# A change to a kernel

A Trainium2 kernel in raw Bass. Each change is traced through the code before it is run; then its result is given, and at the end why.

## The inputs

From the reference program:

~~~python
D_MODEL = 1024
BATCH = 1
SEQ = 1024
DEPTH = 2
GRID_W = 64
CTX_LEN = 256
EPS = 1e-6
NEG = -1e30
Q_BLOCK = 128
ROPE_DIM = 64
ROPE_THETA = 10000.0
A_HEADS = 8
A_KV_HEADS = 2
A_HEAD_DIM = ROPE_DIM
A_WINDOW = 128
B_HEADS = 4
B_HEAD_DIM = ROPE_DIM
C_HEADS = 4
C_Q_RANK = 256
C_KV_RANK = 128
C_NOPE_DIM = 128
C_ROPE_DIM = ROPE_DIM
C_V_DIM = 128
D_HEADS = 8
D_HEAD_DIM = 64
D_WIN_ROWS = 8
D_WIN_COLS = 16
MIX_EVEN = A_HEADS * A_HEAD_DIM + B_HEADS * 2 * B_HEAD_DIM
MIX_ODD = C_HEADS * C_V_DIM + D_HEADS * D_HEAD_DIM
EVEN_SPLITS = (A_HEADS * A_HEAD_DIM, A_KV_HEADS * A_HEAD_DIM, A_KV_HEADS * A_HEAD_DIM, B_HEADS * 2 * B_HEAD_DIM, B_HEADS * 2 * B_HEAD_DIM, B_HEADS * 2 * B_HEAD_DIM, MIX_EVEN)
ODD_SPLITS = (C_Q_RANK, C_KV_RANK, C_ROPE_DIM, D_HEADS * D_HEAD_DIM, D_HEADS * D_HEAD_DIM, D_HEADS * D_HEAD_DIM, MIX_ODD)
IN_EVEN = sum(EVEN_SPLITS)
IN_ODD = sum(ODD_SPLITS)
DEPTH_2 = 1
PLE_DIM = 256
HEAD_DIM = 64
ATTN_WIDTH = D_MODEL // 2
SSM_GROUP = 16
def setup_inputs(seed=0):
    out = dict(first_inputs(seed))
    for name, value in second_inputs(seed + 1).items():
        if name != "x":
            out[name + "_2"] = value
    return out
def setup_inputs(seed=0):
    import zlib
    import numpy as np
    out = dict(_drawn_inputs(seed))
    spreads = {}
    factors = {'ev_norm_g': 8.0,
     'ev_b_ada': 3.395,
     'ev_a_sink': 8.0,
     'ev_b_lambda': 8.0,
     'ev_b_subln_g': 8.0,
     'od_norm_g': 8.0,
     'od_b_ada': 4.978,
     'od_c_q_norm_g': 8.0,
     'od_c_kv_norm_g': 8.0,
     'od_d_rpb': 8.0,
     'final_norm_g': 3.056,
     'mix_norm_2': 8.0,
     'q_norm_2': 8.0,
     'k_norm_2': 8.0,
     'lambda_re_2': 64.0,
     'lambda_im_2': 55.016,
     'log_dt_2': 57.976,
     'b_re_2': 64.0,
     'b_im_2': 64.0,
     'c_re_2': 64.0,
     'c_im_2': 64.0,
     'b_glu_2': 40.836,
     'ple_norm_2': 64.0,
     'p_2': 2.893,
     'w_ple_gate_2': 4.329,
     'w_ple_proj_2': 2.895}
    for name, (base, spread) in spreads.items():
        noise = np.random.default_rng([zlib.crc32(name.encode()), seed]).standard_normal(out[name].shape)
        drawn = base * np.exp(spread * noise) if base else spread * noise
        out[name] = jnp.asarray(drawn.astype(out[name].dtype))
    for name, factor in factors.items():
        out[name] = (out[name] * factor).astype(out[name].dtype)
    return out
~~~

## The kernel

This version passes the check below. Parts that the changes do not touch are left out, as marked.

~~~python
import math
from contextlib import ExitStack
import numpy as np
import concourse.bass as bass
from concourse import mybir
F32 = mybir.dt.float32
ACT = mybir.ActivationFunctionType
ALU = mybir.AluOpType
AX_X = mybir.AxisListType.X
P = 128
D = 1024
KC = D // P
S = 1024
L = 256
NT = S // P
NTC = (S + L) // P
EPS = 1e-6
MASKED = -3e30
HD = 64
# ... lines 20 to 26 left out
def shape_constants():
# ... lines 28 to 37 left out
    window = np.where(np.abs(np.arange(384)[None] - P - p) <= 128, 0.0, MASKED)
    delta = p - (np.arange(1024)[None] - 7 * P)
    mult = dilated_multiplicity(delta)
    dilated = np.where(mult > 0, np.log(np.maximum(mult, 1.0)) * HD ** 0.5, MASKED)
# ... lines 42 to 83 left out
def build(nc, io, out):
    x, ctx_in = io["x"][0], io["ctx"][0]
    ctx = ExitStack()
    with ctx:
        def sb(name, n, dt=F32):
            return ctx.enter_context(nc.sbuf_tensor(name, [P, n], dt))
        def sem(name):
            return ctx.enter_context(nc.semaphore(name))
# ... lines 92 to 107 left out
        RQ = sb("RQ", 16384)
        RW = sb("RW", 2 * 4096)
        RP = sb("RP", 7168)
        RX = sb("RX", 3 * 1024)
        RS = sb("RS", 4 * 512)
# ... lines 113 to 115 left out
        cos_t = sb("cos_t", NT * 64)
        sin_t = sb("sin_t", NT * 64)
        RM = sb("RM", 1024)
        gate = sb("gate", 2 * D)
        small = sb("small", 344)
        YR = sb("YR", 2 * 512)
        hT3 = hT[:, :].rearrange("p (k t) -> p k t", k=KC)
        def q_view(at, *shape):
            n = int(np.prod(shape))
            v = RQ[:, at:at + n]
# ... lines 126 to 128 left out
        psum = ctx.enter_context(nc.psum_tensor("psum", [P, 8, 512], F32))
# ... lines 130 to 148 left out
        s_xs = [sem(f"x_tile{i}_stored") for i in range(4)]
        s_sq = sem("square_sums_ready")
        s_var = sem("variance_ready")
        s_rstd = sem("rstd_ready")
# ... lines 153 to 159 stand in the diff
        s_rope = sem("column_rotations_loaded")
        s_raw = sem("rpb_rows_loaded")
# ... lines 162 to 166 left out
        s_ot = sem("pair_outputs_copied")
# ... lines 168 to 185 left out
        s_gstore = [sem(f"block2_gate{i}_stored") for i in range(3)]
# ... lines 187 to 193 left out
        s_final = [sem(f"final_rows{i}_stored") for i in range(4)]
# ... lines 195 to 234 left out
        def new_weights(src, k, ncols, slot=None):
# ... lines 236 to 244 left out
        def w_buf(n):
            w = weights[n]
            o, home = (w["slot"] % 2 * 4096, RW) if w["slot"] < 2 else ((w["slot"] - 2) * 4096, RQ)
# ... lines 248 to 254 left out
        def plan_ada_chunk(a):
            j = len(a["w"]) + (0 if a["part"] == "cols" else 4)
            step = {"n": None, "fill": None, "turned": []}
            if len(a["w"]) < a["chunks"]:
                first = a["layer"] == 0 and a["part"] == "cols"
# ... lines 260 to 275 left out
        def plan_groups(tiles, gain, modulated, by_columns=False):
# ... lines 277 to 279 left out
                g = {"tiles": tiles[at:at + n], "first": xn_count[0] + at, "after": None, "gain": gain, "mod": modulated,
                     "j": 1 if tiles[at] >= NT else 0, "by_columns": by_columns, "fills": [None] * KC, "planned": 0, "side": None}
# ... lines 282 to 299 left out
            r = {"kind": "norm", "tiles": [{"t": t, "x": new_x(), "rq": new_rms(), "xn": xn_count[0] + i}
                                           for i, t in enumerate(tiles)], "groups": gs, "jobs": jobs}
# ... lines 302 to 306 left out
        def plan_proj(src, k, ncols, kind, tiles, dst, side="dve", turns=0, lhs=None, gain=None, y=None, turned_by=None,
                      back=False, hooks=None, jobs={}, needs={}):
            n = new_weights(src, k, ncols)
            r = {"kind": kind, "w": n, "dst": dst, "turns": turns, "lhs": lhs or "h", "gain": gain, "y": y, "tiles": [],
                 "back": back}
# ... lines 312 to 325 left out
                r["tiles"].append(j)
# ... lines 327 to 347 left out
        def plan_crossed(srcs, dsts, columns, rows_at, first_at):
# ... lines 349 to 354 left out
            for i, n in enumerate(ws):
                for b in range(2):
                    block = [w_buf(n)[:, :, 256 * b + P * j:256 * b + P * j + P] for j in range(2)]
# ... lines 358 to 366 left out
        def plan_seven(kind, src, tiles, dst, plain, pieces, sums_at, first_at, y=None, gain=None, back=False, turned_by=None):
# ... lines 368 to 370 left out
            r = {"kind": kind, "w": n, "dst": dst, "turns": turns, "lhs": "h", "gain": gain, "y": y, "tiles": [], "back": back,
                 "plain": [], "seven": [], "slab": new_slab(n, pieces), "first_at": first_at}
# ... lines 373 to 383 left out
                r["tiles"].append(j)
# ... lines 385 to 395 left out
                r["tiles"] += [a, b]
# ... lines 397 to 405 left out
        def plan_direct(src, k, blocks, ntok, dst, rhs="h"):
            n = new_weights(src, k, src.shape[2])
            r = {"kind": "direct", "w": n, "dst": dst, "rhs": rhs, "fills": []}
            for b, c0 in enumerate(blocks):
                for t0 in range(0, ntok, 512):
                    m = main.new("act" if len(r["fills"]) % 2 else "dve")
# ... lines 412 to 428 stand in the diff
                tiles = [(lane, P * j, kt) for j, kt in enumerate(u["key_tiles"]) for lane in range(2)]
                if kind == "latent":
                    tiles.sort()
                if kind == "diff":
                    tiles = [x for x in tiles if x[0] == 0]
                cuts = list(range(len(tiles) % 4 if kind == "diff" else 0, len(tiles), 4))
                cuts = ([0] if cuts[0] else []) + cuts + [len(tiles)] if cuts else [0, len(tiles)]
                n = len(cuts) - 1
                for c in range(n):
# ... lines 438 to 442 left out
                    else:
                        ch["f"] = turn.new("act" if c % 2 or (n == 3 and c == 2) or kind == "diff" else "dve")
# ... lines 445 to 456 left out
            if kind == "diff":
# ... lines 458 to 495 left out
            r = {"kind": kind, "w": ws, "yT": yT, "src": src, "dst": dst, "tiles": [], "groups": gs, "gated_here": False,
                 "jobs": planned([(place, gs[g], n) for place, g, n in schedule]), "pairs_out": [],
                 "slabs": [new_slab(n, p) for n, p in zip(ws, pieces)]}
            for i, t in enumerate(tiles):
                r["tiles"].append({"t": t, "m": [None, None], "x": new_x(), "xn": xn_count[0] + i, "rq": None, "rq2": None, "at": i,
                                   "turned": None})
            def turn_later(i):
                r["tiles"][i]["turned"] = [turn.new("dve"), turn.new("act")]
# ... lines 504 to 510 left out
                pair = {"at": p, "tiles": r["tiles"][2 * p:2 * p + 2], "quads": [None, None]}
                r["pairs_out"].append(pair)
                for name in ("rq", "rq2") if kind == "final" else ("rq",):
                    for j in pair["tiles"]:
# ... lines 515 to 520 left out
                        for i, j in enumerate(pair["tiles"]):
# ... lines 522 to 534 left out
        stages = []
        with_ctx, tokens = list(range(NTC)), list(range(NT))
        ada_w = io["ev_w_ada"][0]
        even_cols, even_rows = plan_ada(ada_w, 0, "cols", True), plan_ada(ada_w, 0, "rows", True)
        odd_cols, odd_rows = [plan_ada(io["od_w_ada"][0], 1, part, False) for part in ("cols", "rows")]
# ... lines 540 to 547 left out
        def plan_first(src, tiles, dst):
# ... lines 549 to 552 left out
            r["tiles"] = [{"t": t, "m": main.new("dve"), "hook": None, "jobs": jobs.get(t, []), "now": now.get(t, []),
                           "needs": {4: gs[1], 8: gs[2]}.get(t)} for t in tiles]
            for j in r["tiles"]:
# ... lines 556 to 558 left out
                    r["tiles"][i]["f"] = turn.new("act")
                    r["tiles"][i]["st"] = new_stage(r["tiles"][i]["f"])
                if j["t"] >= 4:
                    number_turns(j["jobs"])
            weights[n]["last"] = r["tiles"][-1]["m"]
# ... lines 564 to 570 left out
        def full_pieces(k0, w):
            return [{"at": at, "k0": k0 + at, "w": min(512, w - at), "add": None} for at in range(0, w, 512)]
        def short_first(k0, w):
            cuts = [0] + list(range(w % 512, w + 1, 512))
            return [{"at": a, "k0": k0 + a, "w": b - a, "add": None} for a, b in zip(cuts, cuts[1:]) if b > a]
        def banded_pieces(t, mask):
            lo, hi = max(t - 1, 0), min(t + 2, NT)
            local = [{"at": 0, "k0": lo * P, "w": (hi - lo) * P, "add": mask(t, lo, hi)}] if t < NT else []
# ... lines 579 to 593 stand in the diff
                              RP[:, 0:4096], RQ[:, 15360:15616], turned_by="act")
                   for j, (kind, dst_j) in enumerate((("rope", qbT), ("rope", kbT), ("copy", vb)))]
        pairs = []
# ... lines 597 to 607 stand in the diff
        gate_homes = RP[:, 2048:6144], RP[:, 6144:6400]
        stages += [plan_seven("gate", kview(we[:, 2304 + 512 * j:2816 + 512 * j]), with_ctx, yT[:, 4 * j:4 * j + 4, :],
                              (2, 0)[j], pieces[j], *gate_homes, (y_even, 512 * j), gain=(None, "subln")[j]) for j in range(2)]
        first_group = [((4, 1), 0, 2), ((5, 0), 0, 2), ((5, 1), 0, 2), ((6, 0), 0, 2)]
        def out_sums_at(y):
            def at(p):
                v = hT3[:, :, S:S + L] if p == 1 else y[:, :, 256 * (p - 2):256 * (p - 1)]
# ... lines 615 to 617 left out
        out_pieces = [[RQ[:, 10240 + 1024 * i:11264 + 1024 * i] for i in range(3)], [RQ[:, 13312 + 1024 * i:14336 + 1024 * i] for i in range(3)]]
# ... lines 619 to 624 left out
        qnT, knT, vm, kpT = q_view(0, 4, 1024), q_view(4096, 4, 1280), q_view(9216, 10, 512), RQ[:, 14336:15616]
        qpT = RX[:, 0:2048].rearrange("p (a b) -> p a b", a=2)
# ... lines 627 to 634 left out
        stages.append(plan_direct(kview(wqb), 2, [192 * h for h in range(4)], S, qnT, rhs="cq"))
        stages.append(plan_proj(kview(wqb), 2, 768, "rope_part", tokens, qpT, turns=2, lhs="cq"))
        stages.append(plan_direct(kview(wkvb), 1, [256 * h for h in range(4)], S + L, knT, rhs="ckv"))
        stages.append(plan_proj(kview(wkvb), 1, 1024, "copy", with_ctx, vm, side="act", lhs="ckv"))
# ... lines 639 to 645 stand in the diff
                                      for a in range(2)]],
                              "v": vm, "vc": [256 * hp, 256 * hp + 128], "y": 256 * hp, "to": y_odd[t * P:(t + 1) * P, 0:512]})
        att_latent = plan_pairs("latent", pairs, 192 ** -0.5, [odd_rows])
        stages.append(att_latent)
        qdT, kdT, vd = q_view(0, 4, 1024), q_view(4096, 4, 1280), q_view(9216, 10, 512)
        columns = [[RQ[:, 9216 + 1024 * i:10240 + 1024 * i] for i in range(4)],
                   [RQ[:, 13312 + 1024 * i:14336 + 1024 * i] for i in range(3)] + [RP[:, 6144:7168]]]
# ... lines 653 to 658 left out
        bias_tables = [[RX[:, 0:896], RX[:, 896:1792]], [RX[:, 1792:2688], RS[:, 1024:1920]]]
        def grid_bias(lane, hp):
            def table(t, lo, hi):
                b = bias_tables[hp % 2][lane]
                return b[:, 384:640] if t == 0 else b[:, 640:896] if t == NT - 1 else b[:, 0:384]
            return table
        pairs = []
# ... lines 666 to 672 stand in the diff
                              "to": y_odd[:, 512 + 128 * hp:640 + 128 * hp].rearrange("(t p) c -> p t c", p=P)})
        att_grid = plan_pairs("grid", pairs, HD ** -0.5)
        stages.append(att_grid)
        yT2 = q_view(0, 8, 1024)
        pieces = [[RQ[:, c:c + 1024] for c in cs] for cs in ((8192, 9216, 11264), (12288, 13312, 14336))]
        stages += [plan_seven("gate", kview(wo[:, 1984 + 512 * j:2496 + 512 * j]), tokens, yT2[:, 4 * j:4 * j + 4, :],
                              (2, 0)[j], pieces[j], *gate_homes, (y_odd, 512 * j), back=True) for j in range(2)]
        out_pieces = [[RQ[:, c:c + 1024] for c in cs] for cs in ((8192, 9216, 11264), (12288, 13312, 14336))]
# ... lines 681 to 689 left out
        u_ssm = RQ[:, 0:4096].rearrange("p (g s c) -> p g s c", g=32, s=8)
        stages += [prep,
# ... lines 692 to 695 left out
                   ] + [plan_seven(kind, kview(w2[:, c:c + 512]), ts, dst_j, 0, homes[j % 2], RP[:, 0:4096], YR[:, 0:256],
# ... lines 697 to 700 left out
        pairs = []
        for t in tokens:
            for hp in range(4):
                w, m0 = (t + 1) * P, (7 - t) * P
# ... lines 705 to 716 stand in the diff
        def plan_gate():
            n = len(ssm["gates"])
# ... lines 719 to 736 left out
        def product_turned(i):
            return RQ[:, 4096 + 1024 * (i % 4):5120 + 1024 * (i % 4)].rearrange("p (k t) -> p k t", k=KC)
        def last_sums_at(p):
            at = [gate[:, 512 * i:512 * i + 512] for i in range(4)] if p % 2 else [RM[:, 0:512], RM[:, 512:1024], cos_t[:, :], sin_t[:, :]]
# ... lines 741 to 747 left out
        ple = {"kind": "ple", "w": [], "tiles": [], "pairs_ple": [], "slabs": [], "order": []}
        for j in range(2):
            n = new_weights(kview(io["w_ple_gate_2"][0][:, 512 * j:512 * j + 512]), KC, 512)
            ple["w"].append(n)
            ple["slabs"].append(new_slab(n, [RQ[:, c:c + 1024] for c in ((7168, 8192, 9216), (13312, 14336, 15360))[j]]))
        turns_ple = planned([((0, 0), gs[1], 2), ((1, 0), gs[1], 2), ((0, 1), gs[1], 2), ((1, 1), gs[1], 2)])
        ple["tiles"] = [{"t": t, "x": new_x(), "fg": [None, None], "fp": [None, None], "jobs": [[], []]} for t in tokens]
        for p in range(4):
            pair = {"at": p, "tiles": ple["tiles"][2 * p:2 * p + 2], "quads": [None, None]}
# ... lines 757 to 761 left out
                    for i, j in enumerate(pair["tiles"]):
# ... lines 763 to 770 left out
                        pair["tiles"][i]["fp"][c] = main.new("dve")
# ... lines 772 to 775 left out
        block = ctx.enter_context(nc.Block())
        def xn_slot(i):
            return RP[:, (i % 7) * 1024:(i % 7 + 1) * 1024]
        def x_slot(i):
            if i % 4 < 3:
                return RX[:, (i % 4) * 1024:(i % 4 + 1) * 1024]
            if i < out_even["tiles"][0]["x"]:
                return gate[:, 0:1024]
            if i in [j["x"] for j in out_odd["tiles"]]:
                return RQ[:, 15360:16384]
            return YR[:, 0:1024]
# ... lines 787 to 795 left out
        def pair_slot(st, u, lane):
            kind = st["kind"]
            i = 2 * (u["at"] % (2 if kind == "latent" else 3)) + lane
            if kind in ("window", "grid"):
                return RP[:, 848 * i:848 * i + 848]
            return RP[:, 1280 * i:1280 * i + 1280] if i < 4 else RX[:, 1280 * (i - 4):1280 * (i - 3)]
        bada_row = [RX[:, 2048:3072], RM[:, 0:1024]]
# ... lines 803 to 805 left out
        p_nat = RQ[:, 8192:10240].rearrange("p (t c) -> p t c", t=8)
        w_proj = RQ[:, 10240:12288].rearrange("p (k c) -> p k c", k=2)
        pT = [RQ[:, 3072:4096], RQ[:, 12288:13312]]
        PAIRS = HALVES + ("diff", "latent")
        PROJ = ("rope", "kv_window", "copy", "gate", "latent_in", "rope_part", "qknorm", "ssm_in")
        y_stage_of = [j["st"] for s in stages if s["kind"] == "gate" for j in s["tiles"]]
        def stored_until(stage):
            n = [0, 0, 0, 0]
            for s in stages:
                if s["kind"] in ("gated", "final", "plain"):
                    for j in s["tiles"]:
                        n[j["x"] % 4] += 16
# ... lines 818 to 832 stand in the diff
        row_m = RM[:, 0:1024]
        bank_o = psum[:, 7, :]
        def pair_turned(c):
# ... lines 836 to 845 stand in the diff
                return hT3[:, k, t0:t0 + n], src
            o = hT3[:, k, 0:S].rearrange("p (b r c) -> p r b c", b=8, r=16)[:, t0 // 64:(t0 + n) // 64]
# ... lines 848 to 850 left out
        endw = [RQ[:, 4096 + 2048 * i:6144 + 2048 * i].rearrange("p (r s c) -> p r s c", r=16, s=8) for i in range(2)]
        end_turned = RP[:, 0:4096].rearrange("p (r j n) -> p r j n", r=16, j=2)
        ca = [v.rearrange("p (r t c) -> p r t c", r=16, t=9) for v in (RQ[:, 8192:10496], RP[:, 4096:6400])]
        d_diag = RQ[:, 10496:11008].rearrange("p (g c) -> p g c", g=32)
        toeplitz_rows = RQ[0:16, 4096:8192].rearrange("p (g c) -> p g c", g=32)
        rot_made = [RP[:, 2048 * i:2048 * i + 2048].rearrange("p (r m) -> p r m", r=16) for i in range(2)]
        uT = RQ[:, 4096:8192].rearrange("p (g m) -> p g m", g=32)
        endT = RQ[:, 12288:16384].rearrange("p (r j n) -> p r j n", r=16, j=2)
        rot = [RQ[:, 8192 + 2048 * i:10240 + 2048 * i].rearrange("p (r m) -> p r m", r=16) for i in range(2)]
        vst = [v.rearrange("p (r m) -> p r m", r=16) for v in (RX[:, 0:2048], RP[:, 4096:6144])]
        xst = [RQ[:, 12288 + 2048 * i:14336 + 2048 * i].rearrange("p (r m) -> p r m", r=16) for i in range(2)]
        locT = RP[:, 0:4096].rearrange("p (g c) -> p g c", g=32)
        ca8 = [RQ[:, 2048 * i:2048 * i + 2048].rearrange("p (r c) -> p r c", r=16) for i in range(2)]
        y_loc = RQ[:, 8192:12288].rearrange("p (s c) -> p s c", s=8)
        glT = RQ[:, 4096:8192].rearrange("p (k t) -> p k t", k=4)
        wglu = RX[:, 0:2048].rearrange("p (k c) -> p k c", k=4)
        b_glu = RM[:, 512:1024]
        def glu_slot(i):
            return RQ[:, 12288 + 512 * (i % 2):12800 + 512 * (i % 2)]
        def y_tile(i):
            return RQ[:, 1024 * (i % 3):1024 * (i % 3) + 1024]
        def gate_tile(i):
            return RQ[:, 13312 + 1024 * (i % 3):14336 + 1024 * (i % 3)]
        cT = RS[:, 0:512].rearrange("p (j r c) -> p j r c", j=2, r=16)
        bb = RS[:, 512:1024].rearrange("p (j r c) -> p j r c", j=2, r=16)
        bnat = YR[:, 0:512].rearrange("p (j r c) -> p j r c", j=2, r=16)
        pw = gate[:, 0:288].rearrange("p (j r t) -> p j r t", j=2, r=16)
        pwr = gate[:, 288:544].rearrange("p (j r s) -> p j r s", j=2, r=16)
        cnat = sin_t[:, 0:512].rearrange("p (j h n) -> p j h n", j=2, h=2)
        sp16 = [cos_t[:, 16 * i:16 + 16 * i] for i in range(32)]
        phases = [(gate[:, 1568 + 32 * i:1584 + 32 * i], gate[:, 1584 + 32 * i:1600 + 32 * i]) for i in range(7)]
        lre, lim, ldt = sp16[0], sp16[1], sp16[2]
        rtmp = RX[:, 0:2304]
        last_dil = att_dil["pairs"][-1]
# ... lines 885 to 909 left out
                j = ple["tiles"][i]
# ... lines 911 to 914 left out
                sp.wait_ge(s_final[r], 32 * len(range(r, len(ple["tiles"]), 4)))
        @block.gpsimd
        def _(gp):
# ... lines 918 to 931 left out
                    turn.wait_full(gp, out_mix["tiles"][i - 3]["turned"][1])
# ... lines 933 to 937 left out
            def load_ssm_parameters():
# ... lines 939 to 947 left out
                par(RQ[:, 10496:11008], io["d_skip_2"][0].rearrange("(a n) -> a n", a=1).broadcast_to([P, 512]))
                for two in range(2):
                    q = slice(64 * two, 64 * two + 64)
# ... lines 951 to 957 stand in the diff
                k = st["kind"]
                if k == "norm":
                    for j in st["tiles"]:
# ... lines 961 to 965 left out
                        load_x(j, x[t * P:(t + 1) * P, :] if t < NT else ctx_in[(t - NT) * P:(t - NT + 1) * P, :])
# ... lines 967 to 977 left out
                elif k == "ssm_prep":
# ... lines 979 to 981 left out
                    gp.dma_start(out_weights[0], RQ[:, 8192:10496]).then_inc(s_kept[1], 16)
# ... lines 983 to 987 left out
                elif k in PAIRS:
# ... lines 989 to 991 left out
                    if k == "dilated":
                        gp.wait_ge(s_xn, out_odd["tiles"][-1]["xn"] + 1)
                        gp.dma_start(mask_dilated, io["k_mask_dilated"]).then_inc(s_mask, 16)
                    def load_rpb(hp):
# ... lines 996 to 1002 left out
                    def build_tables(hp):
                        gp.wait_ge(s_raw, 256 * (hp + 1))
                        if hp >= 2:
                            main.wait_drained(gp, ps[8 * (hp - 2) + 7]["pieces"][-1]["m"][1])
                        gp.wait_ge(s_table, table_step(gp.tensor_scalar(rpb_rows, rpb_rows, HD ** 0.5, None, ALU.mult)))
                        m3 = mask_grid.rearrange("p (b r c) -> p b r c", b=3, r=16)
                        m1 = mask_rows.rearrange("p (r c) -> p r c", r=16)
                        for lane in range(2):
                            rows = rpb_rows[:, 384 * lane:384 * lane + 384].rearrange("p (r b c) -> p b r c", r=16, b=3)
                            o = bias_tables[hp % 2][lane].rearrange("p (b r c) -> p b r c", b=7, r=16)
                            n = table_step(gp.tensor_tensor(o[:, 0:3], rows, m3, ALU.add))
                            for i, blocks in ((3, (1, 2)), (5, (0, 1))):
                                for j, b in enumerate(blocks):
# ... lines 1016 to 1018 left out
                    def sink_columns(u):
# ... lines 1020 to 1025 left out
                        gp.tensor_scalar(slots[:, 2 * (u["at"] % 3):2 * (u["at"] % 3) + 2, u["w"]],
                                         sink[:, 2 * u["hp"]:2 * u["hp"] + 2], 1.0, None, ALU.mult).then_inc(s_sink, 1)
# ... lines 1028 to 1036 left out
                    if k == "window":
                        for u in ps[:2]:
                            sink_columns(u)
                    late = 2 if k == "window" else 0
                    for at in range(len(ps) + late):
                        if k == "window" and at + 2 < len(ps):
                            sink_columns(ps[at + 2])
                        if at < late or not ps[at - late]["last"]:
                            continue
# ... lines 1046 to 1052 stand in the diff
                        else:
# ... lines 1054 to 1064 stand in the diff
                    for j in st["tiles"]:
                        g = y_loaded[0]
                        y_loaded[0] += 1
# ... lines 1068 to 1074 left out
                elif k in ("gated", "final", "plain"):
# ... lines 1076 to 1078 left out
                    def src_of(j):
                        t = j["t"]
                        if st["src"] is not None:
                            return st["src"][t * P:(t + 1) * P, :]
                        return x[t * P:(t + 1) * P, :] if t < NT else ctx_in[(t - NT) * P:(t - NT + 1) * P, :]
# ... lines 1084 to 1090 left out
                    ts = st["tiles"]
# ... lines 1092 to 1106 left out
                elif k == "ssm":
# ... lines 1108 to 1111 left out
                    gp.dma_start(RQ[:, 12288:16384], end_weights).then_inc(s_endT, 16)
                    gp.dma_start(RQ[:, 8192:12288], rotations).then_inc(s_rotated, 16)
# ... lines 1114 to 1134 left out
                    load_y_and_gate(out_mix["tiles"][0])
                    gp.dma_start(p_nat, io["p_2"][0, 0].rearrange("(t p) c -> p t c", p=P)).then_inc(s_p, 16)
                    store_gate(st["gates"][12])
                    for j in out_mix["tiles"][1:3]:
# ... lines 1139 to 1143 left out
                    ts = st["tiles"]
                    for i, j in enumerate(ts):
                        if i < 4:
                            gp.wait_ge(s_xn, out_mix["tiles"][4 + i]["xn"] + 1)
# ... lines 1148 to 1151 left out
        def _(pe):
# ... lines 1153 to 1161 left out
            def turn_groups(jobs):
                for g, k in jobs:
                    if k == 0:
                        pe.wait_ge(s_xn, g["first"] + len(g["tiles"]))
                    f = g["fills"][k]
                    turn.wait_free(pe, f)
                    for i in range(len(g["tiles"])):
# ... lines 1169 to 1305 left out
                for j in st["tiles"][:4]:
# ... lines 1307 to 1313 left out
                for j in st["tiles"]:
# ... lines 1315 to 1323 left out
                        turn_stage(st, st["tiles"][i])
# ... lines 1325 to 1333 left out
            for si, st in enumerate(stages):
# ... lines 1335 to 1342 left out
                    unturned = (st, st["tiles"][-1])
# ... lines 1344 to 1347 left out
                    ts = st["tiles"]
# ... lines 1349 to 1354 left out
                                last = pe.transpose(turn.bank(f)[:, b * P:(b + 1) * P], y_tile(j["at"])[:, c0:c0 + P], ident[:, :])
# ... lines 1356 to 1376 left out
                                    for j in pair["tiles"]:
# ... lines 1378 to 1382 left out
                            for i, j in enumerate(pair["tiles"]):
# ... lines 1384 to 1460 left out
                        pending.append((turn, st["tiles"][-3]["f"]))
# ... lines 1462 to 1489 left out
                        fs = [(main, st["tiles"][-1]["m"])]
# ... lines 1491 to 1494 left out
                elif k in PAIRS:
# ... lines 1496 to 1518 left out
                        for i, (lane, at, _) in enumerate(ch["tiles"]):
# ... lines 1520 to 1522 left out
                    def pair_values(u, chunks):
                        settle(copied)
                        pe.wait_ge(s_ot, u["g"])
                        n_last = len(u["key_tiles"]) - 1
                        for ch in u["turns"][chunks]:
                            ch["ring"].wait_drained(pe, ch["f"])
                            for i, (lane, at, kt) in enumerate(ch["tiles"]):
                                p_t = pair_turned(ch["c"])[:, i * P:(i + 1) * P]
                                vc = u["vc"][lane]
                                first, final = at == 0, at == n_last * P
# ... lines 1533 to 1690 left out
                                for j in pair["tiles"][::-1]:
# ... lines 1692 to 1694 left out
                            for j in pair["tiles"]:
# ... lines 1696 to 1865 left out
        def _(dve):
# ... lines 1867 to 1923 left out
                    n = len(g["tiles"]) * P
# ... lines 1925 to 2010 left out
            def gated_y(st, j, g):
# ... lines 2012 to 2016 left out
                else:
                    dve.wait_ge(s_rstd, att_diff["pairs"][-1]["rq"] + 1)
# ... lines 2019 to 2112 left out
                    for j in pair["tiles"]:
# ... lines 2114 to 2118 left out
                        for j in pair["tiles"]:
# ... lines 2120 to 2123 left out
                    for j in pair["tiles"]:
# ... lines 2125 to 2135 left out
                    a, b = pair["tiles"]
# ... lines 2137 to 2141 left out
                            for i, j in enumerate(pair["tiles"]):
# ... lines 2143 to 2181 left out
                    for j in pair["tiles"]:
# ... lines 2183 to 2230 left out
            for si, st in enumerate(stages):
                k = st["kind"]
                if k == "norm":
                    for j in st["tiles"][:4]:
# ... lines 2235 to 2247 left out
                    for j in st["tiles"][4:8]:
# ... lines 2249 to 2260 left out
                        drained(turn, dve.tensor_copy(product_turned(j["at"])[:, 0:4, :].rearrange("p k t -> p (k t)"), turn.bank(f)), f)
                    out_pairs(st, product, product_out)
                elif k == "crossed":
# ... lines 2264 to 2269 left out
                    for b in (1, 3):
                        f = st["context"][b]
                        main.wait_full(dve, f)
                        drained(main, dve.tensor_copy(st["dst"][1][:, b, S:S + L], main.bank(f)[:, 0:L]), f)
# ... lines 2274 to 2289 left out
                    for j in st["tiles"]:
# ... lines 2291 to 2302 left out
                            norm_tile(first_norm["tiles"][8])
# ... lines 2304 to 2306 left out
                            norm_tile(first_norm["tiles"][9])
                elif k in PROJ:
# ... lines 2309 to 2392 left out
                    if k == "ssm_in":
                        first = stages[si + 1]
# ... lines 2395 to 2404 left out
                elif k in PAIRS:
# ... lines 2406 to 2415 left out
                    def minima(u, lane, c):
# ... lines 2417 to 2419 left out
                        if k == "grid" and u["first"] and c == 0:
                            dve.wait_ge(s_tables, u["hp"] + 1)
# ... lines 2422 to 2428 left out
                        if add is None:
# ... lines 2430 to 2433 left out
                        elif k == "window":
                            start = sink[:, 2 * u["hp"] + lane:2 * u["hp"] + lane + 1]
# ... lines 2436 to 2449 left out
                            n = len(ch["tiles"]) * P
                            drained(ring, dve.tensor_copy(pair_turned(ch["c"])[:, 0:n], ring.bank(ch["f"])[:, 0:n]), ch["f"])
                    def divide(u):
# ... lines 2453 to 2461 left out
                        if k != "diff":
# ... lines 2463 to 2465 left out
                        p0, p1 = pair_slot(st, u, 0)[:, 0:u["w"]], pair_slot(st, u, 1)[:, 0:u["w"]]
                        sig(stt(p0, p1, mix[:, at:at + 1], p0, ALU.mult, ALU.add), s_mix)
# ... lines 2468 to 2491 stand in the diff
                        for c in range(len(u["pieces"])):
                            for lane in (1, 0):
                                minima(u, lane, c)
                    if k == "diff":
# ... lines 2496 to 2595 left out
        def _(act):
# ... lines 2597 to 2711 left out
            for si, st in enumerate(stages):
# ... lines 2713 to 2738 left out
                elif k in ("gated", "final", "plain"):
# ... lines 2740 to 2757 left out
                    def out_rows(pair):
                        for name in ("rq", "rq2") if k == "final" else ("rq",):
                            for j in pair["tiles"]:
                                first = k == "final" and name == "rq"
                                counts[first] += 1
                                act.wait_ge(s_sq2 if first else s_res, counts[first])
# ... lines 2764 to 2791 left out
                elif k in PROJ:
# ... lines 2793 to 2841 left out
                    if unturned is not None and stages[si + 1]["kind"] not in PROJ:
# ... lines 2843 to 2845 left out
                elif k in PAIRS:
                    ps = st["pairs"]
                    def exponential(u, lane):
# ... lines 2849 to 2851 left out
                        if k == "window":
# ... lines 2853 to 2858 left out
                    def turned_chunks(u, chunks):
                        for ch in chunks:
# ... lines 2861 to 2867 left out
                            ring.consumed(fn(pair_turned(ch["c"])[:, 0:n], ring.bank(ch["f"])[:, 0:n], ACT.Copy), ch["f"])
                    def pair_outputs(u):
                        if k == "latent":
# ... lines 2871 to 2879 stand in the diff
                            main.wait_full(act, ps[u["at"] - 2]["back"])
                        fn(pair_out(u["g"]), bank_o[:, 0:P], ACT.Copy).then_inc(s_ot, 1)
                    if k == "diff":
# ... lines 2883 to 2980 left out
def kernel(**inputs):
# ... lines 2982 to 2985 left out
    for name, a in list(inputs.items()) + list(shape_constants().items()):
        a = np.ascontiguousarray(a)
        arrays[f"in_{name}"] = a
        io[name] = nc.dram_tensor(f"in_{name}", a.shape, mybir.dt.from_np(a.dtype), kind="ExternalInput").ap()
# ... lines 2990 to 2993 left out
~~~

## The check

Each version is built for the chip and then run in the instruction-level simulator with its race detector on. The run must end, and the outputs must be finite and agree with the reference within bounds. A version can fail by a data race, a semaphore race, a deadlock, NaN or inf, wrong values, a read of memory that it has not written, or a refusal by the build. The simulator fills memory that was never written with NaN and refuses most reads of bytes that still belong to an earlier tile. The race detector takes semaphore waits and drains, with what follows from them, as order. Queue order serves between TensorE's matmuls and transposes, except in the row-tile case below; on another engine it does not order a compute instruction's write after an earlier compute instruction's read, whatever the distance. It also counts as data races, when nothing orders them, two engines on one PSUM bank and 32-partition quadrant, reads included; two matmuls from different row tiles of one tiling mode into one bank and quadrant; and two Pool instructions in which different Q7 cores both read or both write the same 16 partitions, the cores being counted from each operand's start partition. A wait on an engine's compute instruction covers its earlier compute instructions. Most reads of SBUF or PSUM bytes last written under another tensor's name are refused, padding included.

## Change 1, to the kernel above

~~~diff
--- before.py
+++ after.py
@@ -153,7 +153,7 @@
         s_xn = sem("normed_tile_ready")
         s_res = sem("residual_tile_ready")
         s_stage = sem("stage_ready")
-        s_ystore = [sem("y_block0_stored"), sem("y_block1_stored")]
+        s_ystore = [sem(f"y_block{i}_stored") for i in range(4)]
         s_yload = [sem(f"y_stage{i}_loaded") for i in range(4)]
         s_silu = sem("silu_ready")
         s_mask = sem("masks_loaded")
@@ -412,17 +412,21 @@
                     r["fills"].append({"m": m, "b": b, "c0": c0, "t0": t0, "n": min(512, ntok - t0)})
                     weights[n]["last"] = m
             return r
-        block_count = [0]
+        homes_taken = [0, 0, 0, 0]
         pair_count, chunk_count = [0], [0]
         HALVES = ("window", "grid", "dilated")
         def plan_pairs(kind, pairs, scale, asides=()):
             todo = list(asides)
+            blocks, opened, among = {}, 0, 4 if kind == "dilated" else 2
             for at, u in enumerate(pairs):
                 u["at"], u["g"] = at, pair_count[0]
                 pair_count[0] += 1
                 if u["first"]:
-                    block_count[0] += 1
-                u["block"] = block_count[0] - 1
+                    home = 2 if kind in ("window", "diff") and u["t"] >= NT else opened % among
+                    opened += home == opened % among
+                    blocks[u["block"]] = home, homes_taken[home]
+                    homes_taken[home] += 1
+                u["home"], u["stored"] = blocks[u["block"]]
                 u["w"] = sum(pc["w"] for pc in u["pieces"])
                 u["aside"], u["turns"] = None, []
                 u["rq"] = new_rms() if kind == "diff" and at == len(pairs) - 1 else None
@@ -579,15 +583,18 @@
             at = sum(pc["w"] for pc in local)
             tiles = (list(range(lo, hi)) if t < NT else []) + list(range(NT, NTC))
             return local + [{"at": at, "k0": S, "w": L, "add": None}], tiles
+        def context_between(pairs):
+            tokens_of, context_of = pairs[:4 * NT], pairs[4 * NT:]
+            return [u for i, c in enumerate(context_of) for u in tokens_of[4 * i:4 * i + 4] + [c]]
         pairs = []
         for t in with_ctx:
             for hp in range(4):
                 pieces, tiles = banded_pieces(t, lambda t, lo, hi: mask_window[:, (lo - t + 1) * P:(hi - t + 1) * P])
-                pairs.append({"t": t, "hp": hp, "first": hp == 0, "last": hp == 3, "pieces": pieces, "key_tiles": tiles,
+                pairs.append({"t": t, "hp": hp, "block": t, "first": hp == 0, "last": hp == 3, "pieces": pieces, "key_tiles": tiles,
                               "qk": [[(qaT[64 * a:64 * a + 64, hp, t * P:(t + 1) * P], kaT[64 * a:64 * a + 64, hp // 2, :])
                                       for a in range(2)]],
                               "v": va, "vc": [64 * (hp // 2)] * 2, "y": 128 * hp, "to": y_even[t * P:(t + 1) * P, 0:512]})
-        stages.append(plan_pairs("window", pairs, HD ** -0.5, [even_rows]))
+        stages.append(plan_pairs("window", context_between(pairs), HD ** -0.5, [even_rows]))
         qbT, kbT, vb = q_view(0, 4, 1280), q_view(5120, 4, 1280), q_view(10240, 10, 512)
         homes = [[RX[:, 1024 * i:1024 * i + 1024] for i in range(3)], [RP[:, 4096 + 1024 * i:5120 + 1024 * i] for i in range(3)]]
         stages += [plan_seven(kind, kview(we[:, 768 + 512 * j:1280 + 512 * j]), with_ctx, dst_j, (2, 0, 0)[j], homes[j % 2],
@@ -597,11 +604,11 @@
         for t in with_ctx:
             k0 = 0 if t < NT else S
             for h in range(4):
-                pairs.append({"t": t, "hp": h, "first": h == 0, "last": h == 3, "pieces": short_first(k0, S + L - k0),
+                pairs.append({"t": t, "hp": h, "block": t, "first": h == 0, "last": h == 3, "pieces": short_first(k0, S + L - k0),
                               "key_tiles": list(range(k0 // P, NTC)),
                               "qk": [[(qbT[b:b + 64, h, t * P:(t + 1) * P], kbT[b:b + 64, h, :]) for b in (0, 64)]],
                               "v": vb, "vc": [128 * h], "y": 128 * h, "to": y_even[t * P:(t + 1) * P, 512:1024]})
-        att_diff = plan_pairs("diff", pairs, HD ** -0.5, [odd_cols])
+        att_diff = plan_pairs("diff", context_between(pairs), HD ** -0.5, [odd_cols])
         stages.append(att_diff)
         yT = q_view(0, 8, 1280)
         pieces = [[RQ[:, c:c + 1024] for c in cs] for cs in ((10240, 11264, 12288), (13312, 14336, 15360))]
@@ -639,7 +646,7 @@
         pairs = []
         for t in tokens:
             for hp in range(2):
-                pairs.append({"t": t, "hp": hp, "first": hp == 0, "last": hp == 1, "pieces": full_pieces(0, S + L),
+                pairs.append({"t": t, "hp": hp, "block": t, "first": hp == 0, "last": hp == 1, "pieces": full_pieces(0, S + L),
                               "key_tiles": list(range(NTC)),
                               "qk": [[(qnT[:, 2 * hp + a, t * P:(t + 1) * P], knT[:, 2 * hp + a, :]) for a in range(2)],
                                      [(qpT[64 * a:64 * a + 64, hp, t * P:(t + 1) * P], kpT[64 * a:64 * a + 64, :])
@@ -666,7 +673,7 @@
         for hp in range(4):
             for t in tokens:
                 pieces, tiles = banded_pieces(t, lambda t, lo, hi: [grid_bias(a, hp)(t, lo, hi) for a in range(2)])
-                pairs.append({"t": t, "hp": hp, "first": t == 0, "last": t == NT - 1, "pieces": pieces, "key_tiles": tiles,
+                pairs.append({"t": t, "hp": hp, "block": hp, "first": t == 0, "last": t == NT - 1, "pieces": pieces, "key_tiles": tiles,
                               "qk": [[(qdT[64 * a:64 * a + 64, hp, t * P:(t + 1) * P], kdT[64 * a:64 * a + 64, hp, :])
                                       for a in range(2)]],
                               "v": vd, "vc": [128 * hp, 128 * hp + 64], "y": 128 * t,
@@ -705,12 +712,13 @@
                 pieces = full_pieces(0, w)
                 for pc in pieces:
                     pc["add"] = mask_dilated[:, m0 + pc["at"]:m0 + pc["at"] + pc["w"]]
-                pairs.append({"t": t, "hp": hp, "first": hp == 0, "last": hp == 3, "pieces": pieces,
+                pairs.append({"t": t, "hp": hp, "block": t, "first": hp == 0, "last": hp == 3, "pieces": pieces,
                               "key_tiles": list(range(t + 1)),
                               "qk": [[(qT[64 * a:64 * a + 64, hp, t * P:(t + 1) * P], kT[64 * a:64 * a + 64, hp, :])
                                       for a in range(2)]],
                               "v": vl, "vc": [128 * hp, 128 * hp + 64], "y": 128 * hp, "to": y_dil[t * P:(t + 1) * P, :]})
-        att_dil = plan_pairs("dilated", pairs, HD ** -0.5)
+        att_dil = plan_pairs("dilated", [u for n in range(4) for short, long in zip(pairs[4 * n:4 * n + 4], pairs[28 - 4 * n:32 - 4 * n])
+                                         for u in (short, long)], HD ** -0.5)
         stages.append(att_dil)
         ssm = {"kind": "ssm", "gates": [], "send": []}
         gate_w = [new_weights(kview(w2[:, c:c + 512]), KC, 512) for c in (1536, 2560)]
@@ -818,15 +826,6 @@
                 if s is stage:
                     break
             return n
-        def y_blocks_until(stage):
-            n = [0, 0]
-            for s in stages:
-                for u in s.get("pairs", []):
-                    if u["last"]:
-                        n[u["block"] % 2] += 16
-                if s is stage:
-                    break
-            return n
         last_window_scores = [s for s in all_stages if s["kind"] == "window"][0]["pairs"][-1]["pieces"][-1]["m"][1]
         last_norm = all_stages[1]["tiles"][-1]["xn"]
         gates_even_last = [s for s in all_stages if s["kind"] == "gate"][1]["tiles"][-1]["f"]
@@ -836,10 +835,14 @@
             return RP[:, 5120 + c % 4 * 512:5632 + c % 4 * 512]
         def pair_out(g):
             return RS[:, 768 + P * (g % 2):768 + P * (g % 2) + P]
-        def pair_block(st, b):
+        def pair_block(st, home):
             if st["kind"] == "grid":
-                return RQ[:, 14336 + 1024 * (b % 2):15360 + 1024 * (b % 2)]
-            return YR[:, (b % 2) * 512:(b % 2 + 1) * 512]
+                return RQ[:, 14336 + 1024 * home:15360 + 1024 * home]
+            if home < 2:
+                return YR[:, home * 512:(home + 1) * 512]
+            if st["kind"] == "dilated":
+                return gate[:, (home - 2) * 512:(home - 1) * 512]
+            return RQ[:, 15616:16128] if st["kind"] == "window" else RX[:, 2560:3072]
         def normed_out(g, k, src):
             t0, n = g["tiles"][0] * P, len(g["tiles"]) * P
             if not g["by_columns"] or t0 >= S:
@@ -951,7 +954,7 @@
                     for i, name in enumerate(("b_re_2", "b_im_2")):
                         par(bnat[q, i, :, :], io[name][0].rearrange("(r two) n c -> two n r c", two=2)[two], s_param_b)
             res_seen = [0]
-            y_stored = [0, 0]
+            y_stored = [0, 0, 0, 0]
             y_loaded = [0]
             tables = [0]
             for si, st in enumerate(stages):
@@ -1046,7 +1049,7 @@
                         u = ps[at - late]
                         if k == "grid" and u["hp"] + 2 < 4:
                             load_rpb(u["hp"] + 2)
-                        b = u["block"]
+                        b = u["home"]
                         src = pair_block(st, b)
                         if k in HALVES:
                             main.wait_drained(gp, u["back"])
@@ -1054,11 +1057,11 @@
                             gp.wait_ge(s_ot, u["g"] + 1)
                         if k == "grid":
                             src = src.rearrange("p (t c) -> p t c", t=8)
-                        gp.dma_start(u["to"], src).then_inc(s_ystore[b % 2], 16)
-                        y_stored[b % 2] += 16
+                        gp.dma_start(u["to"], src).then_inc(s_ystore[b], 16)
+                        y_stored[b] += 16
                         if k == "grid" and u["hp"] + 2 < 4:
                             build_tables(u["hp"] + 2)
-                    for i in range(2):
+                    for i in range(4):
                         if y_stored[i]:
                             gp.wait_ge(s_ystore[i], y_stored[i])
                 elif k == "gate":
@@ -2468,24 +2471,24 @@
                     def pair_y(u):
                         if k == "diff":
                             dve.wait_ge(s_ot, u["g"] + 1)
-                            y = pair_block(st, u["block"])[:, u["y"]:u["y"] + P]
-                            i = u["hp"]
-                            n = 4 * u["t"] + i
+                            y = pair_block(st, u["home"])[:, u["y"]:u["y"] + P]
+                            i = u["at"] % 4
+                            n = 4 * u["t"] + u["hp"]
                             ins = dve.tensor_tensor_reduce(temp[:, P * i:P * i + P], y, y, 1.0 / 128, 0.0, ALU.mult, ALU.add,
                                                            diff_norm[:, n:n + 1])
                             sig(ins, s_sq if u["rq"] is not None else s_dve)
                             return
-                        if u["first"] and u["block"] >= 2:
-                            dve.wait_ge(s_ystore[u["block"] % 2], 16 * (u["block"] // 2))
+                        if u["first"] and u["stored"]:
+                            dve.wait_ge(s_ystore[u["home"]], 16 * u["stored"])
                         dve.wait_ge(s_rec, u["g"] + 1)
                         if k == "latent":
                             dve.wait_ge(s_chunk, u["turns"][-1]["c"] + 1)
-                            o = pair_block(st, u["block"])[:, u["y"]:u["y"] + 2 * P].rearrange("p (l c) -> p l c", l=2)
+                            o = pair_block(st, u["home"])[:, u["y"]:u["y"] + 2 * P].rearrange("p (l c) -> p l c", l=2)
                             r = recips[:, u["at"] % 3, :].unsqueeze(2).broadcast_to([P, 2, P])
                             sig(tt(o, bank_o[:, 0:2 * P].rearrange("p (l c) -> p l c", l=2), r, ALU.mult), s_ot, att_latent["pairs"][0]["g"])
                             return
                         main.wait_full(dve, u["back"])
-                        o = pair_block(st, u["block"])[:, u["y"]:u["y"] + P].rearrange("p (l c) -> p l c", l=2)
+                        o = pair_block(st, u["home"])[:, u["y"]:u["y"] + P].rearrange("p (l c) -> p l c", l=2)
                         r = recips[:, u["at"] % 3, :].unsqueeze(2).broadcast_to([P, 2, HD])
                         drained(main, tt(o, main.bank(u["back"])[:, 0:P].rearrange("p (l c) -> p l c", l=2), r, ALU.mult), u["back"])
                     def diff_minima(u):
@@ -2871,9 +2874,9 @@
                             return
                         act.wait_ge(s_chunk, u["turns"][-1]["c"] + 1)
                         if k == "diff":
-                            if u["first"] and u["block"] >= 2:
-                                act.wait_ge(s_ystore[u["block"] % 2], 16 * (u["block"] // 2))
-                            fn(pair_block(st, u["block"])[:, u["y"]:u["y"] + P], bank_o[:, 0:P], ACT.Copy,
+                            if u["first"] and u["stored"]:
+                                act.wait_ge(s_ystore[u["home"]], 16 * u["stored"])
+                            fn(pair_block(st, u["home"])[:, u["y"]:u["y"] + P], bank_o[:, 0:P], ACT.Copy,
                                scale=recips[:, u["at"] % 3, 0:1]).then_inc(s_ot, 1)
                             return
                         if u["at"] >= 2:
~~~

### Trace

**Step 1. Hunks in order.**
- `s_ystore`: two semaphores become four.
- `plan_pairs`: `block_count` gives way to `homes_taken`, `u["home"]` and `u["stored"]`, keyed by `u["block"]`.
- `context_between`: reorders the window pairs, then the diff pairs. All five pair lists gain a `"block"` key.
- Dilated: short and long tiles alternate pair by pair, with four homes.
- `y_blocks_until` is removed.
- `pair_block`: homes 2 and 3 are RQ[15616:16128] (window), RX[2560:3072] (diff) and gate[0:1024] (dilated).
- Pool: stores and final waits go by home.
- DVE and ACT: reuse waits take `u["stored"]`, and `temp` is indexed by `at % 4`.

**Step 2. Do the semaphore counts agree?** Window order: `context_between` takes tokens 4i..4i+3, then one context pair. So at = 0..3 is tile 0, at = 4 is tile 8 hp 0, at = 5..8 is tile 1, and at = 19 is tile 8 hp 3. Next, at = 24 is tile 9 hp 0 and at = 39 is tile 9 hp 3.

On a token block `home = opened % 2` and `opened` grows. On a context block home is 2, which never equals 0 or 1, so `opened` stays. Tiles 0, 1, 2 get homes 0, 1, 0. After window `homes_taken` is [4, 4, 2, 0].

Diff first blocks carry stored 4, 4 and (context) 2; afterwards the counts are [8, 8, 4, 0]. Latent gives [12, 12, 4, 0] and grid [14, 14, 4, 0]. Dilated then opens at 14, 14, 4, 0.

Each store does `.then_inc(s_ystore[b], 16)` with `b = u["home"]`, so `16 * u["stored"]` is exactly the sum of all earlier stores at that home. Home 3 starts at zero and the wait is skipped. The numbers agree.

**Step 3. Can two stores on one semaphore be in flight together?** A home's next block begins only after `wait_ge(s_ystore[u["home"]], 16 * u["stored"])`, and its store comes after its writes. So one DMA per semaphore is outstanding. The Trainium skill's DMA page warns that two in flight on one semaphore can fill each other's count; that does not arise here.

**Step 4. Does every reuse wait have a store that can be issued?** In window, tile i ends at 5i+3 and its home reopens at 5i+10. Pool reaches that store at loop index 5i+5, after `sink_columns(ps[5i+7])`. That lies below 5i+10, so Pool need not depend on the blocked pair. Home 2 ends at 19 and reopens at 24. Pool stores it at loop index 21, after the sink of pair 23, still before 24.

Dilated: tile n ends at 8n+6 and tile 7-n at 8n+7; the homes reopen at 8n+16 and 8n+17. Round n = 0 uses homes 0 and 1, n = 1 uses 2 and 3, n = 2 uses 0 and 1, n = 3 uses 2 and 3. No cycle appears through these waits.

**Step 5. Does a store go out before its block is whole?** For the halves Pool waits on `main.wait_drained(gp, u["back"])` of the last pair. All `pair_y` writes of that block are earlier DVE instructions, and a wait on an instruction covers earlier ones. Interleaved pairs of the other tile sit in another home. For diff, `gp.wait_ge(s_ot, u["g"] + 1)` follows ACT's writes in the same way, because g follows the new order.

The final loop `for i in range(4)` waits for all homes before Pool leaves the stage.

**Step 6. Does the reorder break identity by position?** `u["at"]` and `u["g"]` are assigned after reordering, so slots `at % 3` and recips follow issue order. The grid's `ps[8 * (hp - 2) + 7]` concerns an unchanged list. `pairs[-1]` in window and diff is still tile 9 hp 3, so `last_window_scores` and the last `rq` keep their meaning. `last_dil` becomes tile 4 hp 3, still the last issued pair; its users are left out.

`diff_norm` uses `n = 4 * u["t"] + u["hp"]`, so each norm lands at its own column. `temp` at `at % 4` keeps four-pair spacing; the old `hp` index would have reused a column sooner for a context pair, and the hunk avoids that.

**Step 7. Does window home 2 overlap live data?** RQ[15616:16128] lies above the 15360:15616 strip. The weight slot at RQ[12288:16384] covers it if slot 5 is used; the unnamed slots and qaT/kaT/va placement are left out. The following diff operands end at 15360, with `first_at` at 15360:15616. Later the gate slab takes RQ[15360:16384], but by then ACT has waited `s_ystore[2]` ≥ 32 in diff and Pool has waited too.

**Step 8. Does diff home 2 overlap?** `pair_slot` for diff takes RX[0:1280] and RX[1280:2560] at i = 4, 5; home 2 starts at 2560. The vb slab in RX[2048:3072] is read by the projection before. ACT's write needs bank 7 from a later PE matmul, and a wait on that matmul covers PE's earlier matmuls. `bada_row[0]` is RX[2048:3072]. Diff's aside is `odd_cols`, while that buffer is a row bias; its load lines are left out. `x_slot(i)` loads come from Pool after its end wait.

DVE also reads home 2. Tile 8's last read is pair 19 and ACT's next write is pair 24, after DVE's results for later pairs. No overlap is visible.

**Step 9. Does gate[0:1024] hold something during dilated?** `pw` is 0:288, `pwr` 288:544, `phases` 1568:1792. Those belong to the preparation, which stands before dilated, and its products go to DRAM through stores such as `out_weights`. The phases are untouched. Columns 544:1568 have no printed owner; `mask_dilated` is 1024 wide and its home is left out. If it lay there, home 3 would overwrite it, but no printed line says so, and RM is also 1024 wide. `last_sums_at` uses gate much later. Home 2 is first written at pair 8 and home 3 at pair 9, well after preparation reads.

**Step 10. Ranges and operand legality.** `gate[:, (home - 2) * 512:(home - 1) * 512]` gives 0:512 and 512:1024. Dilated `y` reaches 384 + 128 = 512. All homes are SBUF tensors of 128 partitions, written by DVE or ACT from PSUM and read by DMA, which is permitted. Every home column is written before its store, since four pairs of 128 columns fill it.

For dilated t = 7, m0 = 0 and w = 1024; for t = 0, m0 = 896 and w = 128. The masks travel with the pair dicts. Chunk waits for alternating short and long pairs are partly left out; chunk numbers c are consecutive in the new order.

**Step 11. Weighing.** Counts, home rotation and store order close. The riskiest new access is the DVE write into gate[0:1024] in dilated, with the preparation's placement before `att_dil` closing what is visible; the mask's home is the open doubt. The forecast is a pass.

Verdict before the run: it passes the check (chance of passing: 71 in 100).

### Result

The version passed the check. It also gave the right result on a Trainium2 chip.

## Why change 1 passed

A near version failed with a data race:

~~~text
RaceCondition: Single-core race (core 0)
WRITE(RS) without proper synchronization with prior op WRITE(RS) which is DVE instruction #1408, but this WRITE is only synchronized with DVE instructions through #1405.
Prior Instruction I-15566 : DVE TENSOR_TENSOR_REDUCE wait:S[pair_outputs_copied]>=79 out=[dt.float32@RS_set+1920:[[2048, 128], [1, 128]], dt.float32@small_set+285:[[344, 128], [1, 1]]] in=[dt.float32@YR_set+896:[[1024, 128], [1, 128]], dt.float32@YR_set+896:[[1024, 128], [1, 128]], 0, 0.0078125] isa_opcode=174 verify=True op_name=TENSOR_TENSOR_REDUCE rd1_en=True subdim=0 shape=CustomDveShape.TTSS imm2=0.0 row=2 perf_max=0 stateful=False 
[cut]
~~~

From that version to this one:

~~~diff
--- before.py
+++ after.py
@@ -2473,6 +2473,6 @@
                             dve.wait_ge(s_ot, u["g"] + 1)
                             y = pair_block(st, u["home"])[:, u["y"]:u["y"] + P]
-                            i = u["hp"]
-                            n = 4 * u["t"] + i
+                            i = u["at"] % 4
+                            n = 4 * u["t"] + u["hp"]
                             ins = dve.tensor_tensor_reduce(temp[:, P * i:P * i + P], y, y, 1.0 / 128, 0.0, ALU.mult, ALU.add,
                                                            diff_norm[:, n:n + 1])
~~~

The place that could most easily have broken is `temp`, the scratch output of `tensor_tensor_reduce` in diff's `pair_y`. `context_between` puts one context pair after every four token pairs. The old index `i = u["hp"]` therefore no longer cycles through four columns. At at = 38 the pair is tile 7, hp 3. At at = 39 it is tile 9, hp 3. Both would write `temp` columns 384:512.

The near version's message fits. Its prior instruction waits `S[pair_outputs_copied]>=79`, so g = 78, which is diff pair 38 after 40 window pairs. It reads YR+896, which is home 1 at y = 384, and it writes RS+1920. The later write is cut; it is likely pair 39's. That write is ordered with DVE only through #1405, not #1408.

The rule comes from the message: two DVE writes of the same bytes need a wait or an explicit drain between them, and queue order does not serve. The check's text says the same only of a write after a read.

`i = u["at"] % 4` gives columns 2 and 3 for pairs 38 and 39, restoring reuse four pairs apart. `n = 4 * u["t"] + u["hp"]` keeps each norm at its own column. Before the change pairs ran tile by tile, so hp itself cycled. The near version on a chip: not run.

The trace in hindsight. Step 6 decided it: it saw that "the old `hp` index would have reused a column sooner for a context pair", though it gave no pair numbers and no rule for two DVE writes. Step 9 is false in "Columns 544:1568 have no printed owner": `x_slot` returns `gate[:, 0:1024]` for early tiles, and `last_sums_at`, named in the same step, takes gate[0:2048]. Step 11 ranked the gate write as riskiest, while the near version broke at `temp`. Step 10's "four pairs of 128 columns fill it" holds only for window, diff and dilated: a latent block is two pairs of 256 columns and a grid block eight pairs of 128. Steps 7, 8, 9 and 10 rested partly on left-out lines. The pass settles, for the simulator, the doubts over the mask's home, RQ[15616:16128], RX[2560:3072] and the chunk waits; the chip run gave the right result.

To carry over. When work items on one engine are reordered or interleaved, recompute every scratch index taken from an item's identity, such as hp, and list the distance in issue order between two writes of one column. Check that a wait or an explicit drain covers each such pair, since the detector does not take DVE queue order for two writes.
